# Hybrid block: state-space and convolution mixer followed by a routed expert layer

A Trainium2 kernel in Tile, and a series of changes to it. Each change is traced through the code, then its result is given.

The kernel runs a modulated state-space and short-convolution mixer, an output projection, a router and 32 experts over 256 tokens of width 1024. Projection weights of the mixer are loaded by `nc.sync` DMAs, split into a high and a low part by `presplit`, and multiplied in three matmuls by `mm3`; the state-space work is spread over the projections by `ssd_step`. SBUF is one hand-placed `arena` addressed by `at`, plus small `const` tiles and one-buffer slots, nine of which later become, with 16 KB of the arena, the ring for expert weights filled by `eissue`. During the mixer PSUM has three `mm`, two `aux` and three `tr` banks. Semaphores and slot waits come from the framework, which derives them from the order in which the code touches each tile and each byte range.

## The inputs

The reference program's inputs, by name, type and shape:

~~~text
x: float32 [1, 256, 1024]
c: float32 [1, 1024]
w_ada: float32 [1, 1024, 6144]
b_ada: float32 [1, 6144]
g_mix: float32 [1, 1024]
w_in: float32 [1, 1024, 10272]
w_sconv: float32 [1, 3, 1024]
w_sconv_out: float32 [1, 1024, 1024]
w_ssm_conv: float32 [1, 4, 3072]
b_ssm_conv: float32 [1, 3072]
dt_bias: float32 [1, 32]
a_log: float32 [1, 32]
d_skip: float32 [1, 32]
g_ssm_norm: float32 [1, 2048]
w_ssm_out: float32 [1, 2048, 1024]
w_o: float32 [1, 1024, 1024]
g_ffn: float32 [1, 1024]
w_router: float32 [1, 1024, 32]
b_router: float32 [1, 32]
w_gu: float32 [1, 32, 1024, 2048]
b_gu: float32 [1, 32, 2048]
w_down: float32 [1, 32, 1024, 1024]
b_down: float32 [1, 32, 1024]
g_final: float32 [1024]
~~~

## The kernel

This version passes the check below. Parts that the changes do not touch are left out, as marked.

~~~python
from contextlib import ExitStack
import concourse.bass as bass
import concourse.tile as tile
from concourse import mybir
from concourse.masks import make_identity
from concourse._compat import with_exitstack
F32 = mybir.dt.float32
F32R = mybir.dt.float32r
I32 = mybir.dt.int32
AF = mybir.ActivationFunctionType
ALU = mybir.AluOpType
PSUM = bass.MemoryType.PSUM
P = 128
D = 1024
T = 256
NE = 32
NH = 32
EPS = 1e-6
ARENA_KB = 57.5
CAP = 64
XCAP = 32
LIMIT = 7.0
IF_ENGINES = (mybir.EngineType.PE, mybir.EngineType.Activation, mybir.EngineType.DVE)
MANUAL = IF_ENGINES + (mybir.EngineType.Pool,)
def rows_bcast(ap_1d, n):
    return bass.AP(tensor=ap_1d.tensor, offset=ap_1d.offset, ap=[[0, P], [1, n]])
@with_exitstack
def hybrid_block(ctx: ExitStack, tc: tile.TileContext, x, c, w_ada, b_ada, g_mix, w_main, w_dt,
# ... lines 29 to 33 left out
    const = ctx.enter_context(tc.tile_pool(name="const", bufs=1))
    arena_pool = ctx.enter_context(tc.tile_pool(name="arena_pool", bufs=1))
    dram = ctx.enter_context(tc.tile_pool(name="dram", bufs=1, space=bass.MemoryType.DRAM))
    arena = arena_pool.tile([P, int(ARENA_KB * 256)], F32, name="arena")
    slot_pool = ctx.enter_context(tc.tile_pool(name="slot_pool", bufs=1, reuse_waits="tile"))
    def slot(i, nm, dt=F32):
        return slot_pool.tile([P, 4096], dt, tag=f"s{i}", name=nm)
    def at(kb, shape, base=None):
        n = 1
        for d in shape[1:]:
            n *= d
        o = int(kb * 256)
        v = (arena if base is None else base)[:shape[0], o:o + n]
        if len(shape) == 3:
            v = v.rearrange("p (a b) -> p a b", b=shape[2])
        elif len(shape) == 4:
            v = v.rearrange("p (a b c) -> p a b c", b=shape[2], c=shape[3])
        elif len(shape) == 6:
            v = v.rearrange("p (a b c d e) -> p a b c d e", b=shape[2], c=shape[3], d=shape[4],
                            e=shape[5])
        return v
# ... lines 55 to 57 left out
    def wplace():
        n, i = ring_pos
        if n == RING5:
            i = ring_pos[1] = 0
        depth = 5 if n < RING5 else 3
        ring_pos[:] = [n + 1, (i + 1) % depth]
        return at(8 * i, [P, 2, D]) if i < 3 else at(8 * (i - 3), [P, 2, D], ring_more)
    def wload(src):
        t = wplace()
        nc.sync.dma_start(t if len(src.shape) == 3 else
                          t.rearrange("p a (k n) -> p a k n", n=src.shape[-1]), src)
        return t
    eslots = (8, 9, 4, 5, 6, 3, 7, 0, 1, None)
    ering = {}
    eloaded = {}
    epos = [0]
    def order(j):
        e, i = j // 6 % NE, j % 6
        n = j - 6 * (NE - 2)
        if 0 <= n < 8:
            e, i = NE - 2 + n // 4, n % 4
        elif 8 <= n < 12:
            e, i = NE - 2 + (n - 8) // 2, 4 + n % 2
        return e, i
    def eissue(n):
        while epos[0] < n:
            j = epos[0]
            e, i = order(j)
            r = j % len(eslots)
            if r not in ering:
                ering[r] = at(0, [P, 4096]) if eslots[r] is None else slot(eslots[r], f"ring{r}")
            if i < 4:
                src = w_gu[0, e].rearrange("(p k) n -> p k n", k=8)[:, 2 * i:2 * i + 2]
            else:
                src = w_down[0, e].rearrange("(h p q) n -> h p q n", h=2, q=4)[i - 4]
            t = ering[r].rearrange("p (a b) -> p a b", b=2048 if i < 4 else D)
            if e + 1 < NE or i < 4:
                nc.sync.dma_start(t, src)
            else:
                for sl in (slice(0, 2), slice(2, 4)) if i < 5 else (slice(0, 2), slice(2, 3),
                                                                    slice(3, 4)):
                    nc.sync.dma_start(t[:, sl], src[:, sl])
            eloaded[j // (6 * NE), e, i] = t
            epos[0] += 1
    ident = const.tile([P, P], F32, name="ident")
    make_identity(nc, ident)
# ... lines 104 to 106 left out
    misc = slot_pool.tile([P, 640], F32R, tag="misc", name="misc")
    acum_hi = misc[:NH, 0:T]
    acum_lo = misc[:NH, T:2 * T]
    ident_r = misc[:NH, 512:640]
    nc.gpsimd.memset(ones, 1.0)
    nc.gpsimd.affine_select(out=upper, in_=ones, pattern=[[1, P]], compare_op=ALU.is_ge, fill=0.0,
                            base=0, channel_multiplier=-1)
    nc.gpsimd.affine_select(out=strict, in_=ones, pattern=[[1, P]], compare_op=ALU.is_gt, fill=0.0,
                            base=0, channel_multiplier=-1)
    slot_id = const.tile([P, T], F32, name="slot_id")
    nc.gpsimd.iota(slot_id, pattern=[[1, T]], base=1, channel_multiplier=0,
                   allow_small_or_imprecise_dtypes=True)
    nc.vector.tensor_copy(ident_r, ident[:NH])
    nwt = const.tile([P, 4, 2], F32, name="nwt")
# ... lines 121 to 134 left out
    nc.gpsimd.memset(eps, EPS)
    def rsqrt_act(dst, src, n):
        w = dst.shape[-1]
        h, a = (nwt[:, i, 0:w] for i in range(2))
        nc.scalar.activation(a, src, AF.Sqrt, scale=1.0 / n, bias=eps)
        nc.vector.tensor_scalar(h, src, -0.5 / n, -0.5 * EPS, op0=ALU.mult, op1=ALU.add)
        nc.vector.reciprocal(dst, a)
        nc.vector.tensor_tensor(a, dst, dst, op=ALU.mult)
        nc.vector.tensor_tensor(a, a, h, op=ALU.mult)
        nc.vector.scalar_tensor_tensor(dst, a, 1.5, dst, op0=ALU.add, op1=ALU.mult)
    mixer = ExitStack()
    ps = mixer.enter_context(tc.tile_pool(name="ps", bufs=2, space=PSUM, reuse_waits="tile"))
    def pmm(nm, shape=(P, 2, T)):
        return ps.tile(list(shape), F32, tag="mm", name=nm, bufs=3)
    def paux(nm, shape):
        return ps.tile(list(shape), F32, tag="aux", name=nm)
    def ptr(nm, shape):
        return ps.tile(list(shape), F32, tag="tr", name=nm, bufs=3)
    def split(src, hi, lo, lo_engine):
        nc.scalar.activation(hi, src, AF.Copy)
        lo_engine.tensor_tensor(lo, src, hi, op=ALU.subtract)
    def mm3(dst, w, x, first, last):
        nc.tensor.matmul(dst, w[0], x[0], start=first, stop=False)
        nc.tensor.matmul(dst, w[0], x[1], start=False, stop=False)
        nc.tensor.matmul(dst, w[1], x[0], start=False, stop=last)
# ... lines 160 to 164 left out
    def add_weight(load, engines):
        for a, engine in enumerate(engines):
            halves.append((len(raws), load, a, engine))
        raws[len(raws)] = None
    def presplit(n):
        while len(units) < min(n, len(halves)):
            j = len(units)
            i, load, a, engine = halves[j]
            if raws[i] is None:
                raws[i] = load()
            src = raws[i][:, a]
            t, o = parts[j % 4 // 2], 8 * (j % 2)
            hi, lo = at(o, [P, D], t), at(o + 4, [P, D], t)
            split(src, hi, lo, engine)
            units.append((hi, lo))
    def take():
        j = used[0]
        used[0] += 1
        presplit(j + 4)
        return units[j]
# ... lines 185 to 191 left out
    dtb = const.tile([NH, 1], F32, name="dtb")
    alog = const.tile([NH, 1], F32, name="alog")
    dsk_r = at(36, [P, NH])
    crow = at(36.25, [8, P])
    def rows128(v):
        return v.rearrange("o (r p) -> (o r) p", p=P)
    def load_ada(i):
        return wload(w_ada[0, P * i:P * i + P, 0:2048].rearrange("p (a n) -> p a n", a=2))
    def load_x(tb):
        nc.sync.dma_start(x_t[:, tb], x[0, tb * P:(tb + 1) * P])
# ... lines 202 to 227 left out
    TMP = 51.03125
# ... lines 229 to 231 left out
    def turn_small():
        v1p = ptr("v1p", [P, 112])
        nc.tensor.transpose(v1p, v1, ident[:112, :112])
        nc.vector.tensor_copy(v1t, v1p)
        v2p = ptr("v2p", [P, 96])
        nc.tensor.transpose(v2p, v2, ident[:96, :96])
        nc.vector.tensor_copy(v2t, v2p)
    xss = const.tile([P, 2], F32, name="xss")
    rs = const.tile([P, 2], F32, name="rs")
# ... lines 241 to 254 left out
    def ada_mm(pm, i, w):
        for r in range(4):
            nc.tensor.matmul(pm[32 * r:32 * r + 32], cond[:, i:i + 1].to_broadcast([P, 32]),
                             w[:, r // 2, 512 * (r % 2):512 * (r % 2) + 512],
                             start=(i == 0), stop=(i == 7))
# ... lines 260 to 283 left out
    rcol = const.tile([P, 4, 8], F32, name="rcol")
    slot_bc = slot(4, "slot_bc")
    rrow = at(14, [8, P], slot_bc)
    mod_d = dram.tile([4, D], F32, name="mod_d")
    row_loaded = {}
    def load_row(n):
        if n < 32 and n not in row_loaded:
            r, k = n // 8, n % 8
            row_loaded[n] = at(4 + 4 * (n % 3), [P, D], row_ebuf)
            nc.sync.dma_start(row_loaded[n],
                              w_ada[0, P * k:P * k + P, 2048 + D * r:3072 + D * r])
    def row_step(n):
# ... lines 296 to 316 left out
        def turn():
            pt = ptr(f"prt{r}", [8, P])
            nc.tensor.transpose(pt, rcol[:, r], ident)
            nc.vector.tensor_copy(rrow, pt)
            nc.gpsimd.dma_start(mod_d[r].rearrange("(j p) -> j p", p=P), rrow)
        later.append(total)
    def mod_rows(r):
        src = mod_d[r]
        return bass.AP(tensor=src.tensor, offset=src.offset, ap=[[0, P], [1, D]])
    row_next = [0]
    def rows_here(n):
        rows_at[len(items) - 1] = list(range(row_next[0], row_next[0] + n))
        row_next[0] += n
    def add(load, engines, run):
        add_weight(load, engines)
        items.append(run)
    def main(j):
        return lambda: wload(w_main[j])
    POOL2 = (nc.gpsimd, nc.gpsimd)
    MIXED = (nc.gpsimd, nc.vector)
    slot_xs = slot(6, "slot_xs")
    slot_h = slot(3, "slot_h", F32R)
    hT_hi = at(0, [P, 8, T], slot_h)
    hT_lo = at(8, [P, 8, T], slot_h)
    hT_f = at(0, [P, 8, T], slot_xs)
    def make_h():
        def f(k):
            xp = xps[k // 2][:, k % 2]
            if k < 4:
                nc.vector.tensor_scalar(hT_f[:, k], xp, gsc[:, k:k + 1], mflat[:, k:k + 1],
                                        op0=ALU.mult, op1=ALU.add)
            else:
                nc.scalar.activation(hT_f[:, k], xp, AF.Identity, bias=mflat[:, k:k + 1],
                                     scale=gsc[:, k:k + 1])
        def parts_of(k):
            nc.scalar.activation(hT_hi[:, k], hT_f[:, k], AF.Copy)
            nc.vector.tensor_tensor(hT_lo[:, k], hT_f[:, k], hT_hi[:, k], op=ALU.subtract)
        f(0)
        f(4)
        for k in range(4):
            if k < 3:
                f(k + 1)
                f(k + 5)
            parts_of(k)
        presplit(2)
        for k in range(4, 8):
            parts_of(k)
    def proj(dst, w, x, first=True, last=True):
        for k in range(8):
            sl = slice(P * k, P * k + P)
            mm3(dst, (w[0][:, sl], w[1][:, sl]), (x[0][:, k], x[1][:, k]),
                first and k == 0, last and k == 7)
    hx = (hT_hi, hT_lo)
    def proj_pair(pm, x=hx, between=None):
        for a in range(2):
            proj(pm[:, a], take(), x)
            if a == 0 and between:
                between()
    acum = at(34, [NH, T])
    dtx, dz, du, dl, dc, dtv = (at(28 + i, [NH, T]) for i in range(6))
    def run_dt():
        pdt = paux("pdt", [P, T])
        proj(pdt, take(), hx)
        nc.vector.tensor_scalar(dtx, pdt[:NH], dtb, None, op0=ALU.add)
        nc.vector.scalar_tensor_tensor(dz, dtx, -1.0, dtx, op0=ALU.mult, op1=ALU.min)
        nc.scalar.activation(dz, dz, AF.Exp)
        nc.vector.tensor_scalar(du, dz, 1.0, None, op0=ALU.add)
        nc.scalar.activation(dl, du, AF.Ln)
        na = const.tile([NH, 1], F32, name="na")
# ... lines 386 to 400 left out
    def turn_dt():
        dac_p = ptr("dac_p", [P, 4, NH])
        for tb in range(2):
            nc.tensor.transpose(dac_p[:, tb], acum[:, tb * P:tb * P + P], ident[:NH, :NH])
            nc.tensor.transpose(dac_p[:, 2 + tb], dtv[:, tb * P:tb * P + P], ident[:NH, :NH])
        nc.vector.tensor_copy(dac, dac_p)
    def load_dt():
        t = wplace()
        nc.sync.dma_start(t[:, 0], w_dt.rearrange("p k n -> p (k n)"))
        return t
# ... lines 411 to 428 left out
        def finish():
            for a in range(2):
                nc.scalar.activation(dsts[a], ts[a], AF.Silu,
                                     bias=v1t[:, CB0 + ch + a:CB0 + ch + a + 1])
# ... lines 433 to 439 left out
        def run_xs(i=i):
            conv_pair(i, [xs[:, i], xs[:, i + 1]])
            if i == 0:
                turn_dt()
# ... lines 444 to 448 left out
    def cb_group(g):
        pcb = paux(f"pcb{g}", [P, 384])
        nc.tensor.matmul(pcb[:, 0:256], bcx[:, g, 0:P], bcx[:, 4 + g], start=True, stop=True)
        nc.tensor.matmul(pcb[:, 256:384], bcx[:, g, P:T], bcx[:, 4 + g, P:T], start=True, stop=True)
        nc.vector.tensor_tensor(cbm[:, g, 0:P], pcb[:, 0:P], upper, op=ALU.mult)
        nc.vector.tensor_copy(cbm[:, g, P:256], pcb[:, P:256])
        nc.vector.tensor_tensor(cbm[:, g, 256:384], pcb[:, 256:384], upper, op=ALU.mult)
# ... lines 456 to 475 left out
    slot_sg = slot(7, "slot_sg")
    def ssd_scores(hp):
        pa = paux(f"pa{hp}", [P, 2, T])
        for a in range(2):
            h = 2 * hp + a
            sel = ident_r[:, h:h + 1].to_broadcast([NH, P])
            nc.tensor.matmul(pa[:, a], sel, acum_hi, start=True, stop=False)
            nc.tensor.matmul(pa[:, a], sel, acum_lo, start=False, stop=True)
        sg = at(3 * (hp % 3), [P, 2, 384], slot_sg)
        for a in range(2):
            h = 2 * hp + a
            nc.scalar.activation(sg[:, a, 0:256], pa[:, a], AF.Relu, bias=dac[:, 0, h:h + 1],
                                 scale=-1.0)
            nc.scalar.activation(sg[:, a, 256:384], pa[:, a, P:T], AF.Relu,
                                 bias=dac[:, 1, h:h + 1], scale=-1.0)
        nc.scalar.activation(sg, sg, AF.Exp, scale=-1.0)
    def ssd_weights(hp):
        sg = at(3 * (hp % 3), [P, 2, 384], slot_sg)
        g = hp // 4
        nc.vector.tensor_tensor(sg, sg, cbm[:, g:g + 1].to_broadcast([P, 2, 384]), op=ALU.mult)
    sq = at(0, [P, 2, 2, T], slot_bc)
    gn_r = const.tile([P, 4, 2], F32, name="gn_r")
    def ssd_y(hp):
        sg = at(3 * (hp % 3), [P, 2, 384], slot_sg)
        py = ptr(f"py{hp}", [P, T])
        for a in range(2):
            ch = P * hp + 64 * a
            nc.tensor.matmul(py[64 * a:64 * a + 64, :], xst[:, 0, ch:ch + 64], sg[:, a, 0:256],
                             start=True, stop=False)
        for a in range(2):
            ch = P * hp + 64 * a
            nc.tensor.matmul(py[64 * a:64 * a + 64, P:T], xst[:, 1, ch:ch + 64],
                             sg[:, a, 256:384], start=False, stop=True)
        yd = at(9 + hp % 2, [P, T], slot_sg)
        nc.vector.scalar_tensor_tensor(yd, xs[:, hp], dsk[:, hp:hp + 1], py,
                                       op0=ALU.mult, op1=ALU.add)
        nc.vector.tensor_tensor(yz[:, hp], yd, yz[:, hp], op=ALU.mult)
    def ssd_square(hp):
        g, i = hp // 4, hp % 4
        t = sq[:, g % 2, min(i, 1)]
        nc.gpsimd.tensor_tensor(t, yz[:, hp], yz[:, hp], op=ALU.mult)
        if i > 0:
            nc.gpsimd.tensor_tensor(sq[:, g % 2, 0], sq[:, g % 2, 0], t, op=ALU.add)
    def group_norm(g):
        pn = ptr(f"pn{g}", [P, 2])
        for tb in range(2):
            nc.tensor.matmul(pn[:, tb:tb + 1], sq[:, g % 2, 0, tb * P:tb * P + P], ones[:, 0:1],
                             start=True, stop=True)
        rg = gn_r[:, g]
        rsqrt_mean(rg, pn, 512)
        def finish():
            pb = ptr(f"pb{g}", [P, T])
            for tb in range(2):
                nc.tensor.matmul(pb[:, tb * P:tb * P + P], rg[:, tb:tb + 1].to_broadcast([P, P]),
                                 ident, start=True, stop=True)
            for i in range(4):
                ch = 4 * g + i
                nc.vector.scalar_tensor_tensor(yz[:, ch], yz[:, ch],
                                               v1t[:, GN0 + ch:GN0 + ch + 1], pb,
                                               op0=ALU.mult, op1=ALU.mult)
        return finish
    ssd_at = {}
    ssd_late = []
    def place_ssd(pos, fn):
        ssd_at.setdefault(pos, []).append(fn)
    for hp in range(16):
        pos = hp * 20 // 15
        place_ssd(pos + 1, lambda hp=hp: ssd_weights(hp))
        place_ssd(pos + 2, lambda hp=hp: ssd_y(hp))
        place_ssd(pos, lambda hp=hp: ssd_scores(hp))
        place_ssd(pos + 3, lambda hp=hp: ssd_square(hp))
        if hp % 4 == 3:
            place_ssd(pos + 5, lambda g=hp // 4: ssd_late.append(group_norm(g)))
    ssd_pos = [0]
    def ssd_step():
        late, ssd_late[:] = ssd_late[:], []
        for fn in ssd_at.get(ssd_pos[0], []) + late:
            fn()
        ssd_pos[0] += 1
    vs = at(40, [P, 8, T])
    sb = at(TMP, [P, 2, T])
    ub = at(TMP + 2, [P, 2, T + 2])
    ct = at(TMP + 4.015625, [P, 2, T])
    nc.gpsimd.memset(ub[:, :, 0:2], 0.0)
    def run_sb(cp):
        pm = pmm(f"psb{cp}")
        proj_pair(pm, between=ssd_step)
        nc.scalar.activation(sb, pm, AF.Copy)
        ssd_step()
    def run_sx(cp):
        pm = pmm(f"psx{cp}")
        proj_pair(pm, between=ssd_step)
        nc.vector.tensor_tensor(ub[:, :, 2:], sb, pm, op=ALU.mult)
        ssd_step()
        sconv(cp, 0)
    def sconv(cp, a):
        ch = 2 * cp + a
        nc.vector.tensor_scalar(ct[:, a], ub[:, a, 2:2 + T],
                                v1t[:, SW0 + 16 + ch:SW0 + 17 + ch], None, op0=ALU.mult)
        for j in range(2):
            col = SW0 + 8 * j + ch
            nc.vector.scalar_tensor_tensor(ct[:, a], ub[:, a, j:j + T], v1t[:, col:col + 1],
                                           ct[:, a], op0=ALU.mult, op1=ALU.add)
    def run_sc(cp):
        pm = pmm(f"psc{cp}")
        def between():
            ssd_step()
            sconv(cp, 1)
        proj_pair(pm, between=between)
        nc.vector.tensor_tensor(vs[:, 2 * cp:2 * cp + 2], ct, pm, op=ALU.mult)
        ssd_step()
    for cp in range(4):
        for i, (j, run) in enumerate(((0, run_sb), (8, run_sx), (4, run_sc))):
            add(main(j + cp), POOL2, lambda run=run, cp=cp: run(cp))
            if 1 <= 3 * cp + i <= 8:
                rows_here(1)
    merge_t = {}
    sg0 = at(TMP, [P, 2, 2, T])
    yar = at(40, [P, 6, T])
    ybr = at(24, [P, 6, T])
    sgt = [at(30, [P, 2, T]), at(46, [P, 2, T])]
    gate1 = at(TMP + 2, [P, D])
    bd = at(TMP, [64, 512])
    shc = at(31.5, [P, 8])
    bcs2 = at(40, [P, D])
    o_acc = at(32, [P, 2, D])
    gt2 = at(44, [P, D])
    bgu = at(28, [P, 512])
    wr = at(49, [P, 8, NE])
    br = at(50.34375, [P, NE])
    def split_y(i, lo_engine):
        for h in range(2):
            sl = slice(8 * i + 4 * h, 8 * i + 4 * h + 4)
            split(yz[:, sl], merge_t["y"][0][:, sl], merge_t["y"][1][:, sl], lo_engine)
    def split_x():
        slot_v, slot_yh, slot_yl, slot_m = (slot(i, f"slot_m{i}", F32R) for i in (4, 5, 6, 7))
        merge_t["v"] = (at(0, [P, 8, T], slot_v), at(8, [P, 8, T], slot_v))
        merge_t["y"] = (at(0, [P, 16, T], slot_yh), at(0, [P, 16, T], slot_yl))
        merge_t["m"] = (at(0, [P, 8, T], slot_m), at(8, [P, 8, T], slot_m))
        split(vs, *merge_t["v"], nc.vector)
        split_y(0, nc.vector)
    def merged(cp, m):
        m_hi, m_lo = merge_t["m"]
        sl = slice(2 * cp, 2 * cp + 2)
        nc.scalar.activation(m_hi[:, sl], m, AF.Copy)
        nc.vector.tensor_tensor(m_lo[:, sl], m, m_hi[:, sl], op=ALU.subtract)
    def run_gate0(s):
# ... lines 623 to 633 left out
    def run_ya(cp):
        pm = pmm(f"pya{cp}")
        proj_pair(pm, merge_t["v"])
        if cp == 0:
            nc.vector.tensor_tensor(sg0[:, 0], sg0[:, 0], pm, op=ALU.mult)
        else:
            nc.scalar.activation(yar[:, 2 * cp - 2:2 * cp], pm, AF.Copy)
# ... lines 641 to 661 left out
    def gate_load(cp, s):
        return lambda: wload(w_gate[cp, s])
    extra = {}
    def after(fn):
        extra.setdefault(len(items) - 1, []).append(fn)
    for s in range(2):
        add(gate_load(0, s), MIXED, lambda s=s: run_gate0(s))
    for cp in range(4):
        add(lambda cp=cp: wload(w_sconv_out[cp]), MIXED,
            lambda cp=cp: run_ya(cp))
        if cp == 0:
            after(lambda: eissue(2))
    for j in range(8):
        add(lambda j=j: wload(w_ssm_out[j].rearrange("p (a k) n -> p a k n", a=2)), MIXED,
            lambda j=j: run_yb(j))
        if j == 2:
            after(lambda: nc.sync.dma_start(gate1, mod_rows(0)))
        if j == 4:
            after(lambda: eissue(3))
    for cp in range(1, 4):
        for s in range(2):
            add(gate_load(cp, s), MIXED, lambda cp=cp, s=s: run_gate(cp, s))
            if cp == 1 and s == 0:
                after(lambda: nc.sync.dma_start(o_acc, x[0].rearrange("(t p) d -> p t d", p=P)))
            if cp == 1 and s == 1:
                after(lambda: nc.sync.dma_start(wr, w_router[0].rearrange("(k p) e -> p k e", p=P)))
                after(lambda: nc.sync.dma_start(br, rows_bcast(b_router, NE)))
                for h in range(2):
                    after(lambda h=h: nc.sync.dma_start(bd[32 * h:32 * h + 32],
                                                        b_down[0, :, 512 * h:512 * h + 512]))
            if cp == 3 and s == 0:
                after(lambda: nc.sync.dma_start(bcs2, mod_rows(2)))
                after(lambda: prepare_router())
    def wo_load(u):
        hh, kh = u // 2, u % 2
        return wload(w_o[0, 512 * kh:512 * kh + 512, 512 * hh:512 * hh + 512]
                     .rearrange("(a k p) n -> p a k n", a=2, p=P))
    n_half = len(halves)
    for u in range(4):
        add_weight(lambda u=u: wo_load(u), MIXED)
    h2 = at(16, [P, 2, 8, P])
    x2T = {(0, 0): at(24, [P, 4, P]), (0, 1): at(26, [P, 4, P]),
           (1, 0): at(28, [P, 4, P]), (1, 1): at(TMP + 2, [P, 4, P])}
    ss2 = const.tile([P, 2, 3], F32, name="ss2")
    rs2 = const.tile([P, 2], F32, name="rs2")
    lgc = const.tile([P, NE], F32, name="lgc")
    lg = const.tile([P, 2, NE], F32, name="lg")
    mask = const.tile([P, 2, NE], F32, name="mask")
    wt = const.tile([P, 2, NE], F32, name="wt")
    posm = const.tile([P, 2, NE], F32, name="posm")
    m8 = const.tile([P, 2, 8], F32, name="m8")
    nmx = const.tile([P, 2], F32, name="nmx")
    sm = const.tile([P, 2], F32, name="sm")
    cnt = const.tile([P, NE], I32, name="cnt")
    cnt2 = at(31.25, [P, NE - 1]).bitcast(I32)
    cmax = const.tile([P, 1], F32, name="cmax")
    cnt_max = const.tile([P, 1], I32, name="cnt_max")
    place = dict(xg=24, sel=30, selx=31, g=40, u=42, pw=48, pwT=49.5, aT=51.5, ysb=53.5)
    def mt(tag, shape):
        return at(place[tag], shape)
    def one_hot(dst, e, tb, base, weights):
        n = dst.shape[-1]
        v = wt[:, tb, e:e + 1] if weights else rs2[:, tb:tb + 1]
        nc.vector.tensor_scalar(dst, slot_id[:, base:base + n], posm[:, tb, e:e + 1], v,
                                op0=ALU.is_equal, op1=ALU.mult)
    def add_shift(xg, pg, k0):
        w, c = pg.shape[1], pg.shape[2]
        nc.vector.tensor_tensor(xg, pg, shc[:, k0:k0 + w].unsqueeze(2).to_broadcast([P, w, c]),
                                op=ALU.add)
    def select_block(a, b, tb):
        sel = mt("sel", [P, 2, 2 * CAP])
        for i, e in enumerate((a, b)):
            one_hot(sel[:, tb, CAP * i:CAP * i + CAP], e, tb, 0, False)
    def prepare_router():
        pc = paux("pc", [P, NE])
        for k in range(8):
            nc.tensor.matmul(pc, rcol[:, 1, k:k + 1].to_broadcast([P, P]), wr[:, k],
                             start=(k == 0), stop=(k == 7))
        nc.vector.tensor_tensor(lgc, pc, br, op=ALU.add)
        nc.vector.tensor_tensor(wr, wr, rcol[:, 2].unsqueeze(2).to_broadcast([P, 8, NE]),
                                op=ALU.mult)
    presplit(1)
    make_h()
    presplit(3)
    for i, run in enumerate(items):
        late, later[:] = later[:], []
# ... lines 748 to 750 left out
        run()
        for fn in late:
            fn()
        for n in rows_at.get(i, []):
            row_step(n)
        for fn in extra.get(i, []):
            fn()
    presplit(n_half + 4)
    nc.sync.dma_start(shc, mod_d[1].rearrange("(p k) -> p k", k=8))
    nc.sync.dma_start(gt2, mod_rows(3))
    cut = {(0, 0): 512, (0, 512): 512, (1, 0): 512, (1, 512): 256, (1, 768): 256}
    po_of = {}
    def nat(v):
        return v.rearrange("t (p k) -> t p k", k=8)
    def h2_part(tb, c, n):
        return h2[:, tb, :, c // 8:(c + n) // 8].rearrange("t k p -> t p k")
    def w_part(tb, c, k):
        m_hi, m_lo = merge_t["m"]
        tk = slice(tb * P, tb * P + P)
        c0 = 512 * (k % 2) + c % 512
        w = [h[:, c0:c0 + cut[tb, c]] for h in units[n_half + 4 * (c // 512) + k // 2]]
        mm3(po_of[tb, c], (m_hi[:, k, tk], m_lo[:, k, tk]), w, k == 0, k == 7)
    def residual(tb, c):
        sl = slice(c, c + cut[tb, c])
        po = po_of[tb, c]
        nc.vector.tensor_tensor(po, po, gate1[:, sl], op=ALU.mult)
        nc.vector.tensor_tensor(o_acc[:, tb, sl], o_acc[:, tb, sl], po, op=ALU.add)
    def w_out(parts, ks, hooks):
        for k in ks:
            for tb, c in parts:
                if k == 0:
                    po_of[tb, c] = (pmm if cut[tb, c] == 512 else ptr)(f"po{tb}{c}", (P, cut[tb, c]))
                w_part(tb, c, k)
            for fn in hooks.get(k, []):
                fn()
        if ks[-1] == 7:
            for tb, c in parts:
                residual(tb, c)
    def squares(tb, c):
        sl = slice(c, c + cut[tb, c])
        i = (0, 512, 768).index(c)
        nc.scalar.activation(po_of.pop((tb, c)), o_acc[:, tb, sl], AF.Square,
                             accum_out=ss2[:, tb, i:i + 1])
        nc.gpsimd.tensor_tensor(h2_part(tb, c, cut[tb, c]), nat(o_acc[:, tb, sl]),
                                nat(bcs2[:, sl]), op=ALU.mult)
    pls = {}
    def turn_x2(tb, c):
        squares(tb, c)
        n = cut[tb, c] // P
        pt = (pmm if c == 768 else ptr)(f"x2T{tb}{c}", (P, n, P))
        for k in range(n):
            nc.tensor.transpose(pt[:, k], o_acc[:, tb, c + P * k:c + P * k + P], ident)
        r = c % 512 // P
        dst = x2T[tb, c // 512][:, r:r + n]
        if c == 768:
            nc.vector.tensor_copy(dst, pt)
        else:
            nc.scalar.activation(dst, pt, AF.Copy)
    def logits(tb, c):
        if c == 0:
            pls[tb] = paux(f"pl{tb}", [P, NE])
        for k in range(c // P, (c + cut[tb, c]) // P):
            nc.tensor.matmul(pls[tb], x2T[tb, k // 4][:, k % 4], wr[:, k], start=(k == 0),
                             stop=(k == 7))
    def add_squares(tb, i):
        nc.vector.tensor_tensor(ss2[:, tb, 0:1], ss2[:, tb, 0:1], ss2[:, tb, i:i + 1], op=ALU.add)
    def choose(tb):
        l, m = lg[:, tb], mask[:, tb]
        nc.vector.scalar_tensor_tensor(l, pls[tb], rs2[:, tb:tb + 1], lgc, op0=ALU.mult,
                                       op1=ALU.add)
        nc.vector.max(m8[:, tb], l)
        nc.gpsimd.tensor_scalar(nmx[:, tb:tb + 1], m8[:, tb, 0:1], -1.0, None, op0=ALU.mult)
        nc.vector.memset(m8[:, tb, 4:8], 3.0e38)
        nc.vector.match_replace(m, m8[:, tb], l, -3.0e38)
        nc.vector.tensor_tensor(m, m, l, op=ALU.not_equal)
    def weights(tb):
        w, s = wt[:, tb], sm[:, tb:tb + 1]
        nc.scalar.activation(w, lg[:, tb], AF.Exp, bias=nmx[:, tb:tb + 1])
        nc.vector.scalar_tensor_tensor(w, w, 1.0, mask[:, tb], op0=ALU.mult, op1=ALU.mult,
                                       accum_out=s)
        nc.vector.reciprocal(s, s)
        nc.vector.tensor_scalar(w, w, s, None, op0=ALU.mult)
    pps = {}
    def count(tb):
        if tb == 0:
            pps[0] = paux("pp0", [P, NE])
            pps[1] = pmm("pp1", (P, 2, NE))
            nc.tensor.matmul(pps[0], strict, mask[:, 0], start=True, stop=True)
            nc.tensor.matmul(pps[1][:, 0], ones, mask[:, 0], start=True, stop=False)
            nc.tensor.matmul(pps[1][:, 1], ones, mask[:, 0], start=False, stop=False)
        else:
            nc.tensor.matmul(pps[1][:, 0], strict, mask[:, 1], start=False, stop=False)
            nc.tensor.matmul(pps[1][:, 1], ones, mask[:, 1], start=False, stop=True)
        pp = pps[0] if tb == 0 else pps[1][:, 0]
        nc.vector.scalar_tensor_tensor(posm[:, tb], pp, 1.0, mask[:, tb], op0=ALU.add,
                                       op1=ALU.mult)
        select_block(0, 1, tb)
    pgs = {}
    def gather_first(tb, i):
        sel = mt("sel", [P, 2, 2 * CAP])
        if tb == 0:
            pgs[i] = (pmm, ptr)[i](f"pgat{i}", (P, 8, CAP))
        for k in range(8):
            nc.tensor.matmul(pgs[i][:, k], h2[:, tb, k], sel[:, tb, CAP * i:CAP * i + CAP],
                             start=(tb == 0 and k == 0), stop=(tb == 1 and k == 7))
    def add_gathered(i):
        add_shift(mt("xg", [P, 8, P])[:, :, CAP * i:CAP * i + CAP], pgs[i], 0)
    wtT = [at(TMP + 4 + 0.5 * tb, [64, P]) for tb in range(2)]
    def turn_wt(tb, pt):
        for h in range(2):
            nc.tensor.matmul(pt[32 * h:32 * h + 32], wt[:, tb], ident, start=True, stop=True,
                             tile_position=(0, 32 * h))
        nc.scalar.activation(wtT[tb], pt, AF.Copy)
    def bias_product(pb, tb, hh):
        sl = slice(32 * hh, 32 * hh + 32)
        nc.tensor.matmul(pb, wtT[tb][sl], bd[sl], start=True, stop=True, tile_position=(32 * hh, 0))
    def add_bias(pb, tb, hh):
        sl = slice(512 * hh, 512 * hh + 512)
        nc.vector.tensor_tensor(pb, pb, gt2[:, sl], op=ALU.mult)
        nc.vector.tensor_tensor(o_acc[:, tb, sl], o_acc[:, tb, sl], pb, op=ALU.add)
    first, second = range(4), range(4, 8)
    w_out(((0, 0), (1, 0)), range(8),
          {2 * i + 1: [lambda i=i: presplit(n_half + 5 + i)] for i in range(4)})
    eissue(6)
    nc.scalar.activation(rs2[:, 0:1], eps, AF.Sqrt)
    w_out(((0, 512), (1, 512), (1, 768)), first,
          {2: [lambda: turn_x2(0, 0)], 3: [lambda: turn_x2(1, 0)]})
    eissue(7)
    w_out(((0, 512),), second, {5: [lambda: logits(0, 0)], 6: [lambda: logits(1, 0)]})
    w_out(((1, 512),), second, {})
    w_out(((1, 768),), second, {7: [lambda: turn_x2(0, 512), lambda: add_squares(0, 1),
                                    lambda: rsqrt_act(rs2[:, 0:1], ss2[:, 0, 0:1], D)]})
    eissue(9)
    turn_x2(1, 512)
    logits(0, 512)
    choose(0)
    turn_x2(1, 768)
    add_squares(1, 1)
    add_squares(1, 2)
    rsqrt_act(rs2[:, 1:2], ss2[:, 1, 0:1], D)
    eissue(10)
    count(0)
    logits(1, 512)
    logits(1, 768)
    for q in range(4):
        nc.sync.dma_start(bgu[32 * q:32 * q + 32], b_gu[0, :, 512 * q:512 * q + 512])
    choose(1)
    gather_first(0, 0)
    gather_first(0, 1)
    count(1)
    gather_first(1, 0)
    gather_first(1, 1)
    nc.vector.tensor_copy(cnt, pps[1][:, 1])
    nc.vector.tensor_tensor(cnt2, cnt[:, 0:NE - 1], cnt[:, 1:NE], op=ALU.max)
    add_gathered(0)
    nc.vector.tensor_reduce(cmax, pps[1][:, 1], axis=mybir.AxisListType.X, op=ALU.max)
    nc.vector.tensor_copy(cnt_max, cmax)
    add_gathered(1)
    weights(0)
    weights(1)
    mixer.close()
    ps2 = ctx.enter_context(tc.tile_pool(name="ps2", bufs=2, space=PSUM, reuse_waits="tile"))
    ux = slot_pool.tile([P, 640], F32, tag="misc", name="ux")[:64, 0:512]
    def load_expert(e):
        eissue(6 * e + (10 if e == NE - 2 else 6))
        tiles = [eloaded.pop((e // NE, e % NE, i)) for i in range(6)]
        return tiles[:4], tiles[4:]
    def gather(xg, sel, n, nm):
        step = min(8, 512 // n)
        for k0 in range(0, 8, step):
            pg = ps2.tile([P, step, n], F32, tag="gc", name=f"pgat{nm}{k0}")
            for k in range(step):
                for tb in range(2):
                    nc.tensor.matmul(pg[:, k], h2[:, tb, k0 + k], sel[:, tb], start=(tb == 0),
                                     stop=(tb == 1))
            add_shift(xg[:, k0:k0 + step], pg, k0)
    def select(a, b):
        for tb in range(2):
            select_block(a, b, tb)
    def gather_pair(a):
        gather(mt("xg", [P, 8, 2 * CAP]), mt("sel", [P, 2, 2 * CAP]), 2 * CAP, f"{a}")
    def weigh(a, b):
        pw = mt("pw", [P, 2, 3 * CAP])
        for tb in range(2):
            for i, e in enumerate((a, b, a)):
                one_hot(pw[:, tb, CAP * i:CAP * i + CAP], e, tb, 0, True)
    def turn_weights(a):
        pw = mt("pw", [P, 2, 3 * CAP])
        pt = ps2.tile([P, 2, 2, P], F32, tag="tr", name=f"ppw{a}")
        for s in range(2):
            for tb in range(2):
                nc.tensor.transpose(pt[:, s, tb], pw[:, tb, CAP * s:CAP * s + 2 * CAP], ident)
        nc.vector.tensor_copy(mt("pwT", [P, 2, 2, P]), pt)
    def swiglu(pg, pu, g, u):
        nc.vector.tensor_scalar(g, pg, LIMIT, None, op0=ALU.min)
        nc.scalar.activation(pg, g, AF.Sigmoid, scale=1.702)
        nc.vector.tensor_scalar(u, pu, LIMIT, -LIMIT, op0=ALU.min, op1=ALU.max)
        nc.vector.scalar_tensor_tensor(u, u, 1.0, g, op0=ALU.add, op1=ALU.mult)
        nc.vector.tensor_tensor(u, u, pg, op=ALU.mult)
    def gate_up(e, w, xg, s0, between):
        pgu = [ps2.tile([P, 512], F32, tag=f"gu{i}", name=f"pgu{e}{i}", bufs=1) for i in range(2)]
# ... lines 952 to 964 left out
    def act(pgu):
        g = mt("g", [P, 512])
        u = mt("u", [P, 512])
        swiglu(pgu[0], pgu[1], g, u)
        return u
    def turn(e, u, aT=None):
        pt = ps2.tile([P, 4, P], F32, tag="tr", name=f"pact{e}")
        for q in range(4):
            nc.tensor.transpose(pt[:, q], u[:, q:512:4], ident)
        aT = mt("aT", [P, 4, P]) if aT is None else aT
        nc.scalar.activation(aT, pt, AF.Copy)
        return aT
# ... lines 977 to 984 left out
    def add_out(lhs, rhs, nm):
        for tb in range(2):
            for dh in range(2):
                pc = ps2.tile([P, 512], F32, tag="gc", name=f"pc{nm}{tb}{dh}")
# ... lines 989 to 991 left out
    def combine(done=None):
        pwT = mt("pwT", [P, 2, 2, P])
        ysb = mt("ysb", [P, 2, 512])
        for tb in range(2):
            for dh in range(2):
                pc = ps2.tile([P, 512], F32, tag="gc" if tb else f"y{dh}", name=f"pcm{tb}{dh}",
# ... lines 998 to 1003 left out
    def extra_gate_up(e, w, ux):
# ... lines 1005 to 1009 left out
        pgx = [ps2.tile([P, 512], F32, tag="gc", name=f"pgx{e}{i}") for i in range(2)]
# ... lines 1011 to 1023 left out
    def extra_down(e, w, ux):
        pt = ps2.tile([P, 4, 64], F32, tag="tr", name=f"pactx{e}")
# ... lines 1026 to 1029 left out
        py = ps2.tile([P, 512], F32, tag="gc", name=f"pyx{e}")
# ... lines 1031 to 1048 left out
        pp_ = ps2.tile([P, 2, 2, P], F32, tag="tr", name=f"ppwx{e}")
# ... lines 1050 to 1056 left out
    def over(src, e):
        return nc.values_load(src[0:1, e:e + 1], engines=IF_ENGINES, min_val=0, max_val=T) > CAP
    w_of = {}
    def overflow(e):
# ... lines 1061 to 1064 left out
        else:
            with tc.If(over(cnt2, e)):
                with tc.If(over(cnt, e)):
                    extra_down(e, w_of[e][1], ux)
                with tc.If(over(cnt, e + 1)):
                    extra_gate_up(e + 1, w_of[e + 1][0], ux)
    def expert(e, xg, s0, fill, py, cgs, between):
        w = w_of[e]
        pgu = gate_up(e, w[0], xg, s0, between)
# ... lines 1074 to 1077 left out
        overflow(e)
    def last_pair(a, xg, fills, py):
        b = a + 1
        for i, e in enumerate((a, b)):
# ... lines 1082 to 1096 left out
    def leftover():
        for e in range(NE):
            w = load_expert(NE + e)
            for base in (CAP + XCAP, CAP + XCAP + P):
# ... lines 1101 to 1108 left out
                pt = ps2.tile([n, 2, P], F32, tag="tr", name=f"ppwl{e}")
# ... lines 1110 to 1113 left out
                py = [ps2.tile([n, 512], F32, tag=f"y{i}", name=f"pyl{e}{i}", bufs=1)
                      for i in range(2)]
                for h in range(2):
                    pgu = [ps2.tile([n, 512], F32, tag=f"gu{i}", name=f"pgul{e}{i}", bufs=1)
# ... lines 1118 to 1129 left out
                    pa = ps2.tile([P, 4, n], F32, tag="tr", name=f"pactl{e}")
# ... lines 1131 to 1144 left out
    def biases(tb):
        for hh in range(2):
            pb = ps2.tile([P, 512], F32, tag="gc", name=f"pbd{tb}{hh}")
            bias_product(pb, tb, hh)
            add_bias(pb, tb, hh)
    overflow(-1)
    for pr in range(NE // 2):
# ... lines 1152 to 1155 left out
        def fill_a():
# ... lines 1157 to 1163 left out
            for i in range(2):
                py.append(ps2.tile([P, 512], F32, tag=f"y{i}", name=f"py{pr}{i}", bufs=1))
        def fill_b():
            turn_weights(a)
            if not last:
                gather_pair(b + 1)
        def between(k):
            if pr == 0 and k == 1:
                for tb in range(2):
                    turn_wt(tb, ps2.tile([64, P], F32, tag="tr", name=f"wtT{tb}"))
            if pr == 0 and k == 3:
                biases(0)
# ... lines 1176 to 1185 left out
    fs4 = const.tile([P, 2, 2], F32, name="fs4")
    fs = const.tile([P, 2], F32, name="fs")
    def load_gfin():
        nc.sync.dma_start(gfin, rows_bcast(g_final, D))
    def square(tb, dh, junk):
        nc.scalar.activation(junk, o_acc[:, tb, 512 * dh:512 * dh + 512], AF.Square,
                             accum_out=fs4[:, tb, dh:dh + 1])
    og = mt("ysb", [P, 2, 512])
    def final_part(tb, dh, junk, engine=nc.gpsimd):
        square(tb, dh, junk)
        if tb:
            sl = slice(512 * dh, 512 * dh + 512)
            engine.tensor_tensor(og[:, dh], o_acc[:, tb, sl], gfin[:, sl], op=ALU.mult)
# ... lines 1199 to 1215 left out
    with tc.If(most > CAP + XCAP):
        leftover()
        load_gfin()
        for tb in range(2):
            for dh in range(2):
                final_part(tb, dh, ps2.tile([P, 512], F32, tag="gc", name=f"sq{tb}{dh}"),
                           nc.vector)
        finish()
_INS = ['x', 'c', 'w_ada', 'b_ada', 'g_mix', 'w_main', 'w_dt', 'w_gate', 'w_sconv', 'w_sconv_out',
        'w_ssm_conv', 'b_ssm_conv', 'dt_bias', 'a_log', 'd_skip', 'g_ssm_norm', 'w_ssm_out', 'w_o',
        'g_ffn', 'w_router', 'b_router', 'w_gu', 'b_gu', 'w_down', 'b_down', 'g_final']
_OUTS = [((1, 256, 1024), 'float32')]
# ... lines 1228 to 1238 left out
def kernel(**inputs):
# ... lines 1240 to 1246 left out
    for name, a in _layout(inputs).items():
        arrays[f"in_{name}_dram"] = a
        args.append(nc.dram_tensor(f"in_{name}_dram", a.shape, _mybir.dt.from_np(a.dtype), kind="ExternalInput").ap())
    for i, (shape, dtype) in enumerate(_OUTS):
        dt = _mybir.dt.from_np(_np.dtype(dtype))
        args.append(nc.dram_tensor(f"out_{i}_dram", shape, dt, kind="ExternalOutput").ap())
# ... lines 1253 to 1258 left out
~~~

## The check

Each version is built for the chip and then run in the instruction-level simulator with its race detector on. The run must end, and the outputs must be finite and agree with the reference within bounds. A version can fail by a data race (a PSUM bank conflict among them), a semaphore race, a deadlock, NaN or inf, wrong values, a read of memory that it has not written, or a refusal by the build. The simulator fills memory that was never written with NaN and refuses most reads of bytes that still belong to an earlier tile. Tile gives a tile its slot at its first write; tiles of one tag take their slots in the order in which the code first writes them, while other ready work may be reordered; a deadlock over slots is found when the kernel is built.

## Change 1, to the kernel above

~~~diff
--- before.py
+++ after.py
@@ -775,17 +775,16 @@
         po = po_of[tb, c]
         nc.vector.tensor_tensor(po, po, gate1[:, sl], op=ALU.mult)
         nc.vector.tensor_tensor(o_acc[:, tb, sl], o_acc[:, tb, sl], po, op=ALU.add)
-    def w_out(parts, ks, hooks):
-        for k in ks:
-            for tb, c in parts:
-                if k == 0:
-                    po_of[tb, c] = (pmm if cut[tb, c] == 512 else ptr)(f"po{tb}{c}", (P, cut[tb, c]))
+    def w_out(tbs, c, hooks):
+        for tb in tbs:
+            po_of[tb, c] = pmm(f"po{tb}{c}", (P, cut[tb, c]))
+        for k in range(8):
+            for tb in tbs:
                 w_part(tb, c, k)
             for fn in hooks.get(k, []):
                 fn()
-        if ks[-1] == 7:
-            for tb, c in parts:
-                residual(tb, c)
+        for tb in tbs:
+            residual(tb, c)
     def squares(tb, c):
         sl = slice(c, c + cut[tb, c])
         i = (0, 512, 768).index(c)
@@ -797,7 +796,7 @@
     def turn_x2(tb, c):
         squares(tb, c)
         n = cut[tb, c] // P
-        pt = (pmm if c == 768 else ptr)(f"x2T{tb}{c}", (P, n, P))
+        pt = ptr(f"x2T{tb}{c}", [P, n, P])
         for k in range(n):
             nc.tensor.transpose(pt[:, k], o_acc[:, tb, c + P * k:c + P * k + P], ident)
         r = c % 512 // P
@@ -846,15 +845,15 @@
                                        op1=ALU.mult)
         select_block(0, 1, tb)
     pgs = {}
-    def gather_first(tb, i):
+    def gather_first(tb, q):
         sel = mt("sel", [P, 2, 2 * CAP])
         if tb == 0:
-            pgs[i] = (pmm, ptr)[i](f"pgat{i}", (P, 8, CAP))
-        for k in range(8):
-            nc.tensor.matmul(pgs[i][:, k], h2[:, tb, k], sel[:, tb, CAP * i:CAP * i + CAP],
-                             start=(tb == 0 and k == 0), stop=(tb == 1 and k == 7))
-    def add_gathered(i):
-        add_shift(mt("xg", [P, 8, P])[:, :, CAP * i:CAP * i + CAP], pgs[i], 0)
+            pgs[q] = (pmm, ptr)[q](f"pgat{q}", (P, 4, P))
+        for k in range(4):
+            nc.tensor.matmul(pgs[q][:, k], h2[:, tb, 4 * q + k], sel[:, tb],
+                             start=(tb == 0 and k == 0), stop=(tb == 1 and k == 3))
+    def add_gathered(q):
+        add_shift(mt("xg", [P, 8, P])[:, 4 * q:4 * q + 4], pgs[q], 4 * q)
     wtT = [at(TMP + 4 + 0.5 * tb, [64, P]) for tb in range(2)]
     def turn_wt(tb, pt):
         for h in range(2):
@@ -868,29 +867,22 @@
         sl = slice(512 * hh, 512 * hh + 512)
         nc.vector.tensor_tensor(pb, pb, gt2[:, sl], op=ALU.mult)
         nc.vector.tensor_tensor(o_acc[:, tb, sl], o_acc[:, tb, sl], pb, op=ALU.add)
-    first, second = range(4), range(4, 8)
-    w_out(((0, 0), (1, 0)), range(8),
-          {2 * i + 1: [lambda i=i: presplit(n_half + 5 + i)] for i in range(4)})
+    w_out((0, 1), 0, {2 * i + 1: [lambda i=i: presplit(n_half + 5 + i)] for i in range(4)})
     eissue(6)
     nc.scalar.activation(rs2[:, 0:1], eps, AF.Sqrt)
-    w_out(((0, 512), (1, 512), (1, 768)), first,
-          {2: [lambda: turn_x2(0, 0)], 3: [lambda: turn_x2(1, 0)]})
-    eissue(7)
-    w_out(((0, 512),), second, {5: [lambda: logits(0, 0)], 6: [lambda: logits(1, 0)]})
-    w_out(((1, 512),), second, {})
-    w_out(((1, 768),), second, {7: [lambda: turn_x2(0, 512), lambda: add_squares(0, 1),
-                                    lambda: rsqrt_act(rs2[:, 0:1], ss2[:, 0, 0:1], D)]})
+    w_out((0,), 512, {5: [lambda: turn_x2(0, 0)], 7: [lambda: turn_x2(1, 0), lambda: logits(0, 0)]})
+    w_out((1,), 512, {1: [lambda: logits(1, 0)],
+                      2: [lambda: turn_x2(0, 512), lambda: add_squares(0, 1),
+                          lambda: rsqrt_act(rs2[:, 0:1], ss2[:, 0, 0:1], D)],
+                      6: [lambda: logits(0, 512), lambda: choose(0)]})
+    w_out((1,), 768, {2: [lambda: count(0)],
+                      7: [lambda: turn_x2(1, 512), lambda: add_squares(1, 1),
+                          lambda: logits(1, 512)]})
     eissue(9)
-    turn_x2(1, 512)
-    logits(0, 512)
-    choose(0)
     turn_x2(1, 768)
-    add_squares(1, 1)
+    eissue(10)
     add_squares(1, 2)
     rsqrt_act(rs2[:, 1:2], ss2[:, 1, 0:1], D)
-    eissue(10)
-    count(0)
-    logits(1, 512)
     logits(1, 768)
     for q in range(4):
         nc.sync.dma_start(bgu[32 * q:32 * q + 32], b_gu[0, :, 512 * q:512 * q + 512])
@@ -902,9 +894,9 @@
     gather_first(1, 1)
     nc.vector.tensor_copy(cnt, pps[1][:, 1])
     nc.vector.tensor_tensor(cnt2, cnt[:, 0:NE - 1], cnt[:, 1:NE], op=ALU.max)
-    add_gathered(0)
     nc.vector.tensor_reduce(cmax, pps[1][:, 1], axis=mybir.AxisListType.X, op=ALU.max)
     nc.vector.tensor_copy(cnt_max, cmax)
+    add_gathered(0)
     add_gathered(1)
     weights(0)
     weights(1)
~~~

The change runs the output projection one column group after another, moves most of the transposes and `logits`, with `choose(0)` and `count(0)`, into its hooks, and splits the first gather by `k` instead of by expert. Two things are to be checked: whether every `mm`, `tr` and `aux` tile can get its slot in the new order, and whether one `start` per `pgs[q]` bank leaves all four blocks correctly summed.

`po00` and `po10` take two of the three `mm` slots, `po0512` the third. A `po` tile is last touched by the `AF.Square` in `squares`. The hooks at k 5 and 7 run it for `po00` and `po10`, before `po1512` and `po1768` are first written. `turn_x2(0, 512)` precedes `pp1`, and `turn_x2(1, 512)` precedes `pgat0`. In `tr` each `x2T` tile ends with the copy in its own `turn_x2`, ahead of `pgat1`. In `aux`, `choose(0)` ends `pl0` before `count(0)` writes `pp0`. Each slot's earlier owner is finished in code order, so every wait can be met.

`pgs[q]` holds 4 × 128 fp32, which is 2 KiB or one bank. The Trainium skill's PSUM page says that `start` clears the written bits of the whole bank on the quadrants that the matmul writes, not its data. The one `start` is at `tb == 0 and k == 0`; blocks 1 to 3 find clear bits and overwrite, and the four matmuls of `tb` 1 find set bits and add. `add_gathered(q)` uses columns from `4 * q`, matching `h2[:, tb, 4 * q + k]`.

Verdict: it passes the check.

Result: the version passed the check.

## Change 2, to the kernel above

~~~diff
--- before.py
+++ after.py
@@ -779,7 +779,7 @@
         for k in ks:
             for tb, c in parts:
                 if k == 0:
-                    po_of[tb, c] = (pmm if cut[tb, c] == 512 else ptr)(f"po{tb}{c}", (P, cut[tb, c]))
+                    po_of[tb, c] = pmm(f"po{tb}{c}", (P, cut[tb, c]))
                 w_part(tb, c, k)
             for fn in hooks.get(k, []):
                 fn()
@@ -797,7 +797,7 @@
     def turn_x2(tb, c):
         squares(tb, c)
         n = cut[tb, c] // P
-        pt = (pmm if c == 768 else ptr)(f"x2T{tb}{c}", (P, n, P))
+        pt = ptr(f"x2T{tb}{c}", [P, n, P])
         for k in range(n):
             nc.tensor.transpose(pt[:, k], o_acc[:, tb, c + P * k:c + P * k + P], ident)
         r = c % 512 // P
~~~

The change takes every `po` tile of `w_out` from the `mm` tag and every `x2T` PSUM tile of `turn_x2` from the `tr` tag. Two things are to be checked: whether the `mm` slots of `po00` and `po10` can be released before the later `po` tiles need them, and whether the three `tr` slots turn over for all the transposes and `pgat1`.

The `mm` tag has `bufs=3`. The first `w_out` gives two slots to `po00` and `po10`. At `k == 0` the second `w_out` first writes `po0512`, `po1512` and `po1768`, in that order, so five tiles meet three slots. A `po` tile is last touched by the `AF.Square` in `squares`, which for `po00` and `po10` stands in the hooks at k 2 and k 3 of that same `w_out`.

`po0512` takes the third slot. The Square on `po00` needs only `residual`, so ScalarE reaches it and `po1512` gets that slot. In code order the Square on `po10` stands on ScalarE behind the `AF.Copy` out of `x2T00`, whose transposes stand on TensorE behind the first matmul of `po1768`. The kernel's `tc.manual_schedule` makes ScalarE and TensorE issue in code order, and the Trainium skill's PSUM page gives ScalarE as strict FIFO and matmuls as starting in program order. That matmul needs the slot of `po10`, while `po0512`, `po1512` and `po10` hold all three. The circle is closed.

The `tr` slots do turn over: each `x2T` tile ends with the copy in its own `turn_x2`, ahead of `pgat1`.

Verdict: it deadlocks.

Result: the version deadlocked.

~~~text
DeadlockException: Deadlock detected!
Tile ring7_4163 (needed by I-4164, InstDMACopy from kernel.py::95) is waiting for a slot of tag 's0' of pool 'slot_pool' (bufs=1); all of that tag's slots are held by parts0_87.
Tile ring8_4165 (needed by I-4166, InstDMACopy from kernel.py::95) is waiting for a slot of tag 's1' of pool 'slot_pool' (bufs=1); all of that tag's slots are held by parts1_88.
Tile ring6_4094 (needed by I-4095, InstDMACopy from kernel.py::95) is waiting for a slot of tag 's7' of pool 'slot_pool' (bufs=1); all of that tag's slots are held by slot_m7_2858.
Tile po1768_4047 (needed by I-4048, InstMatmult from kernel.py::157) is waiting for a slot of tag 'mm' of pool 'ps' (bufs=3); all of that tag's slots are held by po0512_4039, po10_3972, po1512_4043.
[cut]
~~~

## Change 3, to the kernel above

~~~diff
--- before.py
+++ after.py
@@ -701,7 +701,7 @@
         add_weight(lambda u=u: wo_load(u), MIXED)
     h2 = at(16, [P, 2, 8, P])
     x2T = {(0, 0): at(24, [P, 4, P]), (0, 1): at(26, [P, 4, P]),
-           (1, 0): at(28, [P, 4, P]), (1, 1): at(TMP + 2, [P, 4, P])}
+           (1, 0): at(TMP, [P, 4, P]), (1, 1): at(26, [P, 4, P])}
     ss2 = const.tile([P, 2, 3], F32, name="ss2")
     rs2 = const.tile([P, 2], F32, name="rs2")
     lgc = const.tile([P, NE], F32, name="lgc")
@@ -758,8 +758,10 @@
     presplit(n_half + 4)
     nc.sync.dma_start(shc, mod_d[1].rearrange("(p k) -> p k", k=8))
     nc.sync.dma_start(gt2, mod_rows(3))
+    nc.sync.dma_start(bgu, b_gu)
     cut = {(0, 0): 512, (0, 512): 512, (1, 0): 512, (1, 512): 256, (1, 768): 256}
     po_of = {}
+    order_k = list(range(8))
     def nat(v):
         return v.rearrange("t (p k) -> t p k", k=8)
     def h2_part(tb, c, n):
@@ -769,7 +771,7 @@
         tk = slice(tb * P, tb * P + P)
         c0 = 512 * (k % 2) + c % 512
         w = [h[:, c0:c0 + cut[tb, c]] for h in units[n_half + 4 * (c // 512) + k // 2]]
-        mm3(po_of[tb, c], (m_hi[:, k, tk], m_lo[:, k, tk]), w, k == 0, k == 7)
+        mm3(po_of[tb, c], (m_hi[:, k, tk], m_lo[:, k, tk]), w, k == order_k[0], k == order_k[-1])
     def residual(tb, c):
         sl = slice(c, c + cut[tb, c])
         po = po_of[tb, c]
~~~

The change moves two `x2T` blocks in the arena, adds one whole-array DMA of `b_gu` into `bgu`, and takes the accumulation flags from `order_k`. Two things are to be checked: whether the moved `x2T` blocks overwrite only data with no reads left, `bd` and `x2T[0, 1]` included, and whether `b_gu` has the shape and layout that a single copy into `bgu` needs.

`x2T[1, 0]` is now 512 floats from `TMP` on 128 partitions. `bd = at(TMP, [64, 512])` starts at the same offset with the same 512 floats, so on partitions 0 to 63 the two are the same bytes. The two `b_down` DMAs fill `bd` during the gate steps. `turn_x2(1, 0)`, a hook at k 3, then copies transposed rows of `o_acc` over it. `bias_product` reads `bd[sl]` later, in `biases(0)` of the first expert pair, and so multiplies the routing weights with activations.

A second fault lies at 26 KB: `turn_x2(1, 512)` writes the first two blocks of `x2T[0, 1]` before `logits(0, 512)` reads them. That write comes later in the code and spoils the logits of token block 0, while `bd` is read whatever `tb` is.

The slices of `b_gu` cover 32 × 2048 elements, as many as the 128 × 512 of `bgu`. Whatever layout the single copy leaves, the four kept DMAs after `logits(1, 768)` rewrite all 128 rows. The flags from `order_k` are unchanged. The bias added to `o_acc` is wrong.

Verdict: it gives wrong values.

Result: the version gave wrong values.

~~~text
output 0 (1, 256, 1024): relative error 1.941e-01 (under 2e-2 is asked for); farthest at (0, 221, 491): 1.217894196510315 for -0.9633728265762329
~~~

## Change 4, to the kernel above

~~~diff
--- before.py
+++ after.py
@@ -348,19 +348,13 @@
             else:
                 nc.scalar.activation(hT_f[:, k], xp, AF.Identity, bias=mflat[:, k:k + 1],
                                      scale=gsc[:, k:k + 1])
-        def parts_of(k):
+        def hi(k):
             nc.scalar.activation(hT_hi[:, k], hT_f[:, k], AF.Copy)
-            nc.vector.tensor_tensor(hT_lo[:, k], hT_f[:, k], hT_hi[:, k], op=ALU.subtract)
-        f(0)
-        f(4)
-        for k in range(4):
-            if k < 3:
-                f(k + 1)
-                f(k + 5)
-            parts_of(k)
-        presplit(2)
-        for k in range(4, 8):
-            parts_of(k)
+        def lo(k):
+            engine = nc.gpsimd if k in (1, 3, 5) else nc.vector
+            engine.tensor_tensor(hT_lo[:, k], hT_f[:, k], hT_hi[:, k], op=ALU.subtract)
+        for fn, k in [(0, 0), (0, 4), (0, 1), (1, 0), (2, 0), (0, 5), (0, 2), (1, 1), (2, 1), (0, 3), (1, 2), (2, 2), (0, 6), (1, 3), (2, 3), (0, 7), (1, 4), (2, 4), (1, 5), (2, 5), (1, 6), (2, 6), (1, 7), (2, 7)]:
+            (f, hi, lo)[fn](k)
     def proj(dst, w, x, first=True, last=True):
         for k in range(8):
             sl = slice(P * k, P * k + P)
@@ -536,11 +530,12 @@
         return finish
     ssd_at = {}
     ssd_late = []
-    def place_ssd(pos, fn):
-        ssd_at.setdefault(pos, []).append(fn)
+    def place_ssd(pos, fn, early=False):
+        fns = ssd_at.setdefault(pos, [])
+        fns.insert(0 if early else len(fns), fn)
     for hp in range(16):
         pos = hp * 20 // 15
-        place_ssd(pos + 1, lambda hp=hp: ssd_weights(hp))
+        place_ssd(pos + 1, lambda hp=hp: ssd_weights(hp), True)
         place_ssd(pos + 2, lambda hp=hp: ssd_y(hp))
         place_ssd(pos, lambda hp=hp: ssd_scores(hp))
         place_ssd(pos + 3, lambda hp=hp: ssd_square(hp))
@@ -565,8 +560,8 @@
     def run_sx(cp):
         pm = pmm(f"psx{cp}")
         proj_pair(pm, between=ssd_step)
+        ssd_step()
         nc.vector.tensor_tensor(ub[:, :, 2:], sb, pm, op=ALU.mult)
-        ssd_step()
         sconv(cp, 0)
     def sconv(cp, a):
         ch = 2 * cp + a
~~~

The change reorders `make_h` by an explicit list with some subtractions on GpSimd, puts `ssd_weights` first in its step, and moves an `ssd_step` in `run_sx` ahead of the `ub` product. Two things are to be checked: whether each `hT_f`, `hT_hi` and `hT_lo` block is written before it is read, and whether each `sg` buffer passes through `ssd_scores`, `ssd_weights` and `ssd_y` in that order.

The list has 24 entries, `f`, `hi` and `lo` once per block. Their positions for k 0 to 7 are (0, 3, 4), (2, 7, 8), (6, 10, 11), (9, 13, 14), (1, 16, 17), (5, 18, 19), (12, 20, 21) and (15, 22, 23). Each block is therefore written before it is read, and the framework puts the waits between engines. The GpSimd subtractions of blocks 1, 3 and 5 touch `slot_xs` and `slot_h`, both SBUF. `presplit(3)` after `make_h` still builds units 1 and 2 in turn.

`pos = hp * 20 // 15` gives 0, 1, 2, 4, 5, 6, 8 and so on, so a step holds one `ssd_weights` at most. Scores run at step `pos`, weights at `pos + 1`, `ssd_y` at `pos + 2`; a place inside a step cannot swap steps. The next owner of the `hp % 3` buffer, `hp + 3`, starts at `pos + 4`. In `run_sx` the moved `ssd_step` draws PSUM from `aux` and `tr`, leaving `sb` and the `mm` tile alone, and `sconv(cp, 0)` still follows the `ub` product.

Verdict: it passes the check.

Result: the version passed the check.

## Change 5, on top of change 1

~~~diff
--- before.py
+++ after.py
@@ -67,7 +67,7 @@
         nc.sync.dma_start(t if len(src.shape) == 3 else
                           t.rearrange("p a (k n) -> p a k n", n=src.shape[-1]), src)
         return t
-    eslots = (8, 9, 4, 5, 6, 3, 7, 0, 1, None)
+    eslots = (8, 9, 4, 5, 6, 3, 0, 1, 7, None)
     ering = {}
     eloaded = {}
     epos = [0]
@@ -91,10 +91,10 @@
             else:
                 src = w_down[0, e].rearrange("(h p q) n -> h p q n", h=2, q=4)[i - 4]
             t = ering[r].rearrange("p (a b) -> p a b", b=2048 if i < 4 else D)
-            if e + 1 < NE or i < 4:
+            if e + 2 < NE or i < 4:
                 nc.sync.dma_start(t, src)
             else:
-                for sl in (slice(0, 2), slice(2, 4)) if i < 5 else (slice(0, 2), slice(2, 3),
+                for sl in (slice(0, 2), slice(2, 4)) if (e, i) != (NE - 1, 5) else (slice(0, 2), slice(2, 3),
                                                                     slice(3, 4)):
                     nc.sync.dma_start(t[:, sl], src[:, sl])
             eloaded[j // (6 * NE), e, i] = t
@@ -342,7 +342,7 @@
     def make_h():
         def f(k):
             xp = xps[k // 2][:, k % 2]
-            if k < 4:
+            if k in (0, 1, 2, 3, 6, 7):
                 nc.vector.tensor_scalar(hT_f[:, k], xp, gsc[:, k:k + 1], mflat[:, k:k + 1],
                                         op0=ALU.mult, op1=ALU.add)
             else:
~~~

The change reorders the slots in `eslots`, splits the `w_down` loads of expert 30 too into smaller DMAs, and moves two `make_h` blocks to VectorE. Two things are to be checked: whether slots 0, 1 and 7 have no reads by earlier tiles left when their ring tiles are written, and whether the split DMAs together fill each `w_down` tile.

In the version it starts from, `eissue(6)` is followed by `eissue(9)`, so ring tiles 6, 7 and 8 are all first written in that one call. It stands after the last `w_out`. The last reads of `m_hi` and `m_lo` in slot 7, and of the split weights in `units`, are the `w_part` matmuls before it. Both orders draw slots 0, 1 and 7 in this call, and those matmuls need no DMA issued after it, so the three waits are met. Every ring tile is `[P, 4096]`, and `eloaded` records the tile itself, so readers follow the new order.

A `w_down` tile is viewed as `[P, 4, D]`, and `src` has the same four rows per partition. `e + 2 < NE` fails for experts 30 and 31. Their loads take rows 0:2 and 2:4, or for `(NE - 1, 5)` rows 0:2, 2:3 and 3:4. Either way the four rows are each written once. In `make_h`, `tensor_scalar` computes `xp * gsc + mflat` for blocks 6 and 7, up to rounding the value that `AF.Identity` with `scale` and `bias` gives.

Verdict: it passes the check.

Result: the version passed the check.

## Change 6, to the kernel above

~~~diff
--- before.py
+++ after.py
@@ -582,8 +582,8 @@
             ssd_step()
             sconv(cp, 1)
         proj_pair(pm, between=between)
+        ssd_step()
         nc.vector.tensor_tensor(vs[:, 2 * cp:2 * cp + 2], ct, pm, op=ALU.mult)
-        ssd_step()
     for cp in range(4):
         for i, (j, run) in enumerate(((0, run_sb), (8, run_sx), (4, run_sc))):
             add(main(j + cp), POOL2, lambda run=run, cp=cp: run(cp))
@@ -595,7 +595,7 @@
     ybr = at(24, [P, 6, T])
     sgt = [at(30, [P, 2, T]), at(46, [P, 2, T])]
     gate1 = at(TMP + 2, [P, D])
-    bd = at(TMP, [64, 512])
+    bd = at(53.5, [64, 512])
     shc = at(31.5, [P, 8])
     bcs2 = at(40, [P, D])
     o_acc = at(32, [P, 2, D])
@@ -686,9 +686,6 @@
             if cp == 1 and s == 1:
                 after(lambda: nc.sync.dma_start(wr, w_router[0].rearrange("(k p) e -> p k e", p=P)))
                 after(lambda: nc.sync.dma_start(br, rows_bcast(b_router, NE)))
-                for h in range(2):
-                    after(lambda h=h: nc.sync.dma_start(bd[32 * h:32 * h + 32],
-                                                        b_down[0, :, 512 * h:512 * h + 512]))
             if cp == 3 and s == 0:
                 after(lambda: nc.sync.dma_start(bcs2, mod_rows(2)))
                 after(lambda: prepare_router())
~~~

The change moves an `ssd_step` in `run_sc` ahead of the `vs` product, places `bd` at 53.5 in the arena, and removes the two DMAs from `b_down` after a gate step. Two things are to be checked: whether `ct` and `pm` keep their values across the moved `ssd_step`, and whether `bd` holds `b_down` when `bias_product` reads it.

`ct` is written by `sconv` and `pm` by `proj_pair`. The functions that an `ssd_step` runs write `sg` and `yd` in `slot_sg`, `yz`, `sq` in `slot_bc`, `gn_r`, `nwt`, and PSUM tiles of `aux` and `tr`. An `ssd_step` already runs in `between` while `ct[:, 0]` is live, and `pm` is of tag `mm`. The product therefore reads the same values after the move.

`bd` now covers floats 13,696 to 14,208 of the arena. The two deleted DMAs were what stored `b_down` in it. `turn_x2(1, 512)` and `turn_x2(1, 768)` write `x2T[1, 1]`, floats 13,576 to 14,088. `turn_wt` at `k == 1` writes `wtT[0]`, floats 14,088 to 14,216 on 64 partitions. Columns 0 to 391 of `bd` thus hold transposed activations and columns 392 to 511 routing weights.

For `tb` 0 a single matmul even names `wtT[0]` and `bd` as its two operands, with 120 columns shared. `biases(0)` at `k == 3` reads these bytes; all are written and finite, so no NaN arises, but the bias added to `o_acc` is not `b_down`.

Verdict: it gives wrong values.

Result: the version gave wrong values.

~~~text
output 0 (1, 256, 1024): relative error 1.568e-01 (under 2e-2 is asked for); farthest at (0, 152, 821): 3.6251957416534424 for 1.1920207738876343
~~~

## Change 7, on top of change 1

~~~diff
--- before.py
+++ after.py
@@ -701,7 +701,7 @@
         add_weight(lambda u=u: wo_load(u), MIXED)
     h2 = at(16, [P, 2, 8, P])
     x2T = {(0, 0): at(24, [P, 4, P]), (0, 1): at(26, [P, 4, P]),
-           (1, 0): at(28, [P, 4, P]), (1, 1): at(TMP + 2, [P, 4, P])}
+           (1, 0): at(TMP, [P, 4, P]), (1, 1): at(26, [P, 4, P])}
     ss2 = const.tile([P, 2, 3], F32, name="ss2")
     rs2 = const.tile([P, 2], F32, name="rs2")
     lgc = const.tile([P, NE], F32, name="lgc")
@@ -758,8 +758,10 @@
     presplit(n_half + 4)
     nc.sync.dma_start(shc, mod_d[1].rearrange("(p k) -> p k", k=8))
     nc.sync.dma_start(gt2, mod_rows(3))
+    nc.sync.dma_start(bgu, b_gu)
     cut = {(0, 0): 512, (0, 512): 512, (1, 0): 512, (1, 512): 256, (1, 768): 256}
     po_of = {}
+    order_k = list(range(8))
     def nat(v):
         return v.rearrange("t (p k) -> t p k", k=8)
     def h2_part(tb, c, n):
@@ -769,7 +771,7 @@
         tk = slice(tb * P, tb * P + P)
         c0 = 512 * (k % 2) + c % 512
         w = [h[:, c0:c0 + cut[tb, c]] for h in units[n_half + 4 * (c // 512) + k // 2]]
-        mm3(po_of[tb, c], (m_hi[:, k, tk], m_lo[:, k, tk]), w, k == 0, k == 7)
+        mm3(po_of[tb, c], (m_hi[:, k, tk], m_lo[:, k, tk]), w, k == order_k[0], k == order_k[-1])
     def residual(tb, c):
         sl = slice(c, c + cut[tb, c])
         po = po_of[tb, c]
~~~

The change moves `x2T[1, 0]` to `TMP` and `x2T[1, 1]` to 26 in the arena, adds a whole-array DMA of `b_gu` into `bgu`, and takes the accumulation flags from `order_k`. Two things are to be checked: whether `b_gu` and `bgu` agree in shape and layout for that DMA, and whether the moved `x2T` blocks overwrite only data with no reads left, `bd` and `x2T[0, 1]` included.

The slices `b_gu[0, :, 512 * q:512 * q + 512]` cover 32 × 2048 = 65,536 elements, and `bgu` has 128 × 512, also 65,536. A copy in flat order would spread one row over four partitions, where the kept DMAs put column block q on partitions 32q to 32q + 31. Those four DMAs stand after `logits(1, 768)` and rewrite all 128 rows ahead of the expert loop, so the first copy leaves nothing behind.

`x2T[1, 1]` now shares 26 KB with `x2T[0, 1]`. `logits(0, 512)` reads the old block at k 6 of the `(1,), 512` pass, and `turn_x2(1, 512)` writes the new one at k 7 of the later 768 pass, so that reuse is ordered.

`x2T[1, 0]` starts at `TMP` with 512 floats on 128 partitions. `bd = at(TMP, [64, 512])` is the same bytes on partitions 0 to 63, filled with `b_down` during the gate steps. `turn_x2(1, 0)`, at k 7 of the `(0,), 512` pass, copies transposed activations over it. `bias_product` reads `bd[sl]` afterwards in `biases(0)`, so activations enter `o_acc` as the bias.

Verdict: it gives wrong values.

Result: the version gave wrong values.

~~~text
output 0 (1, 256, 1024): relative error 1.747e-01 (under 2e-2 is asked for); farthest at (0, 221, 491): 1.217894196510315 for -0.9633728265762329
~~~
